# A change to a kernel

A Trainium2 kernel in Tile for eight cores. Each change is traced through the code before it is run; then its result is given, and at the end why.

## The inputs

From the reference program:

~~~python
D_MODEL = 1024
BATCH = 1
SEQ = 128
DEPTH = 2
DEC_BATCH = 1
DEC_SEQ = 512
PAST_LEN = 128
GRID_W = 64
HEAD_DIM = 64
N_Q_HEADS = 8
N_KV_HEADS = 2
Q_PER_KV = N_Q_HEADS // N_KV_HEADS
ATTN_W = N_Q_HEADS * HEAD_DIM
KV_W = N_KV_HEADS * HEAD_DIM
POOL_W = D_MODEL // 4
POOL_GROUPS = 4
POOL_GW = POOL_W // POOL_GROUPS
POOL_WINDOWS = (2, 4, 8, 16)
CONV_W = D_MODEL // 4
CONV_K = 3
N_BRANCH = 3
FFN_HIDDEN = -(-8 * D_MODEL // (3 * 256)) * 256
Q_BLOCK = 128
ROPE_THETA = 10000.0
ROPE_FREQS = HEAD_DIM // 4
EPS = 1e-6
OFF_CB = POOL_W
OFF_CC = OFF_CB + CONV_W
OFF_CH = OFF_CC + CONV_W
OFF_Q = OFF_CH + CONV_W
OFF_K = OFF_Q + ATTN_W
OFF_V = OFF_K + KV_W
OFF_G = OFF_V + KV_W
IN_W = OFF_G + N_BRANCH * D_MODEL
kernel_name = "hybrid_diffusion_pool_conv_gqa_step"
_drawn_inputs = setup_float32
def setup_float32(seed: int = 0) -> dict:
    key = jax.random.key(0)
    ks = jax.random.split(key, 32)
    f = jnp.float32
    n = lambda i, shape, s: jax.random.normal(ks[i], shape, f) * s
    D = D_MODEL
    return {
        'x_prompt': n(0, (BATCH, SEQ, D), 1.0),
        'x_sample': n(1, (DEC_BATCH, DEC_SEQ, D), 1.0),
        'cache_k': n(2, (DEC_BATCH, DEPTH, PAST_LEN, N_KV_HEADS, HEAD_DIM), 1.0),
        'cache_v': n(3, (DEC_BATCH, DEPTH, PAST_LEN, N_KV_HEADS, HEAD_DIM), 1.0),
        'c': n(4, (DEC_BATCH, D), 1.0),
        'c_ctx': n(5, (D,), 1.0),
        'norm1_g': 1.0 + n(6, (DEPTH, D), 0.02),
        'norm2_g': 1.0 + n(7, (DEPTH, D), 0.02),
        'w_ada': n(8, (DEPTH, D, 6 * D), 0.5 * D ** -0.5),
        'b_ada': n(9, (DEPTH, 6 * D), 0.02),
        'w_in': n(10, (DEPTH, D, IN_W), D ** -0.5),
        'w_pool': n(11, (DEPTH, POOL_GROUPS, POOL_GW, POOL_GW), POOL_GW ** -0.5),
        'pool_scale': 1.0 + n(12, (DEPTH, POOL_W), 0.02),
        'conv_w': n(13, (DEPTH, CONV_K, CONV_W), CONV_K ** -0.5),
        'q_norm_g': 1.0 + n(14, (DEPTH, HEAD_DIM), 0.02),
        'k_norm_g': 1.0 + n(15, (DEPTH, HEAD_DIM), 0.02),
        'w_br_pool': n(16, (DEPTH, POOL_W, D), POOL_W ** -0.5),
        'w_br_conv': n(17, (DEPTH, CONV_W, D), CONV_W ** -0.5),
        'w_br_attn': n(18, (DEPTH, ATTN_W, D), ATTN_W ** -0.5),
        'w_o': n(19, (DEPTH, D, D), D ** -0.5),
        'w_gate': n(20, (DEPTH, D, FFN_HIDDEN), D ** -0.5),
        'w_up': n(21, (DEPTH, D, FFN_HIDDEN), D ** -0.5),
        'w_down': n(22, (DEPTH, FFN_HIDDEN, D), FFN_HIDDEN ** -0.5),
        'final_g': 1.0 + n(23, (D,), 0.02),
    }
def setup_float32(seed=0):
    import zlib
    import numpy as np
    out = dict(_drawn_inputs(seed))
    spreads = {}
    factors = {'cache_k': 8.0,
     'cache_v': 8.0,
     'norm1_g': 2.767,
     'norm2_g': 6.676,
     'pool_scale': 8.0,
     'q_norm_g': 8.0,
     'k_norm_g': 7.632,
     'final_g': 8.309}
    for name, (base, spread) in spreads.items():
        noise = np.random.default_rng([zlib.crc32(name.encode()), seed]).standard_normal(out[name].shape)
        drawn = base * np.exp(spread * noise) if base else spread * noise
        out[name] = __import__('jax').numpy.asarray(drawn.astype(out[name].dtype))
    for name, factor in factors.items():
        out[name] = (out[name] * factor).astype(out[name].dtype)
    return out
def setup_inputs():
    return {k: jnp.asarray(v).astype(jnp.bfloat16) for k, v in setup_float32(0).items()}
~~~

## The kernel

This version passes the check below. Parts that the changes do not touch are left out, as marked.

~~~python
from contextlib import ExitStack
import ml_dtypes
import numpy as np
import concourse.bass as bass
import concourse.tile as tile
from concourse import mybir
BF = mybir.dt.bfloat16
F32 = mybir.dt.float32
ACT = mybir.ActivationFunctionType
ALU = mybir.AluOpType
AX = mybir.AxisListType
ALL = ("core_a", "core_b", "hbm")
D = 1024
NT = 640
NP = 128
NS = 512
FF = 352
EPS = 1e-6
CHUNKS = ((0, 256), (256, 640))
CHN = (256, 384)
OFF_CB, OFF_CC, OFF_CH, OFF_Q, OFF_K, OFF_V, OFF_G = 256, 512, 768, 1024, 1536, 1664, 1792
def input_shard_spec():
# ... lines 23 to 47 left out
        def band(L):
            m = np.zeros((L, L), np.float32)
            for t in range(L):
                lo, hi = max(t - w // 2, 0), min(t + w // 2, L)
                m[lo:hi, t] = 1.0 / (hi - lo)
                m[t, t] -= 1.0
            return m
# ... lines 55 to 62 left out
def _rope():
    inv = 10000.0 ** (-np.arange(16, dtype=np.float32) / 16)
    t = np.arange(512)
    row, col = (t // 64).astype(np.float32), (t % 64).astype(np.float32)
    cs = np.zeros((2, 512, 64), np.float32)
    for d in range(64):
        ang = (row if d < 32 else col) * inv[d % 16]
        cs[0, :, d] = np.cos(ang)
        cs[1, :, d] = np.sin(ang) * (-1.0 if d % 32 < 16 else 1.0)
    return cs.reshape(2, 4, 128, 64).transpose(2, 0, 1, 3).copy()
def _const_mats():
    ident = np.eye(128, dtype=np.float32)
    return np.stack([ident, -ident, np.ones((128, 128), np.float32)], 1).astype(ml_dtypes.bfloat16)
def kernel(tc: tile.TileContext, ins: dict, outs: list) -> None:
# ... lines 77 to 81 left out
    PEE = mybir.EngineType.PE
    es = ExitStack()
    with es:
        W = es.enter_context(tc.sbuf_pool(name="weights", bufs=1))
        R = es.enter_context(tc.sbuf_pool(name="recv", bufs=1))
        A = es.enter_context(tc.sbuf_pool(name="acts", bufs=1))
        T = es.enter_context(tc.sbuf_pool(name="tmp", bufs=2))
        PS = es.enter_context(tc.psum_pool(name="ps", bufs=1))
        def mm_tile():
            return PS.tile([128, 512], F32, name="mmps", tag="mm", bufs=4)
        def tr_tile():
            return PS.tile([128, 1024], BF, name="trps", tag="mm", bufs=4)
        def warm(n, cols=384):
            ps = mm_tile()
            for _ in range(n):
                nc.tensor.matmul(ps[:, 0:cols], lhsT=ident, rhs=mats[:].rearrange("p a b -> p (a b)")[:, 0:cols], start=True, stop=True)
        def big_tile():
            return PS.tile([128, 1024], F32, name="bigps", tag="big", bufs=2)
# ... lines 100 to 102 left out
        def ld(**kw):
            if queue[0]:
                o = kw["out"]
                n = int(np.prod(o.shape))
                kw["us"] = max(n * 2 / 330e3, 0.1) if o.shape[-1] >= 256 else max(n / o.shape[-1] * (0.71e-3 if o.shape[-1] <= 64 else 1.42e-3), 0.1)
                pending.append(kw)
            else:
                nc.sync.dma_start(**kw)
        def pumpn(n, after):
            for _ in range(min(n, len(pending))):
                pump(1e-9, after)
        def pump(us, after):
            while pending and us > 0:
                kw = pending.pop(0)
                us -= kw.pop("us")
                i = nc.sync.dma_start(**kw)
                tc.add_manual_dep(i.ins, after.ins.name, mybir.DependencyInfo(mybir.DependencyClass.Sync, mybir.DependencyReason.DATA), reason="load pace")
        xown = A.tile([128, 5, 128], BF, name="xown")
        mats = W.tile([128, 3, 128], BF, name="mats")
        ccol = W.tile([128, 2], BF, name="ccol")
        wadaA = W.tile([128, 2 * D], BF, name="wadaA", tag="wadaA")
        wadaB = W.tile([128, 4 * D], BF, name="wadaB", tag="wadaB")
        wadaC = W.tile([128, 6 * D], BF, name="wadaC", tag="wadaC")
        brow = W.tile([32, 128], BF, name="brow")
# ... lines 127 to 146 left out
        for l in range(2):
            win.append(W.tile([128, 8, 736], BF, name=f"win{l}"))
# ... lines 149 to 152 left out
            wpool.append(W.tile([64, 32], BF, name=f"wpool{l}"))
            pscale.append(W.tile([32, 1], BF, name=f"pscale{l}"))
            cw.append(W.tile([32, 3], BF, name=f"cw{l}"))
            qkg.append(W.tile([128, 2, 64], BF, name=f"qkg{l}"))
            kcn.append(W.tile([128, 64], BF, name=f"kcn{l}"))
            vaug.append(A.tile([128, 6, 65], BF, name=f"vaug{l}"))
            nc.vector.memset(vaug[l][:, :, 64:65], 1.0)
        bands = W.tile([128, 6, 128], BF, name="bands")
        cs = W.tile([128, 2, 4, 64], F32, name="cs")
        def load_in(l, part):
            wv = ins["w_in"][l].rearrange("(k p) n -> p k n", p=128)
            def col(dst, off, n):
                ld(out=win[l][:, :, dst : dst + n], in_=wv[:, :, bass.ds(off, n)])
# ... lines 166 to 180 left out
        def load_qkg(l):
            ld(out=qkg[l][:, 0, :], in_=ins["q_norm_g"][l].unsqueeze(0).broadcast_to((128, 64)))
            ld(out=qkg[l][:, 1, :], in_=ins["k_norm_g"][l].unsqueeze(0).broadcast_to((128, 64)))
        def load_small(l):
            if l:
                load_qkg(l)
            ld(out=kcn[l][:], in_=ins["cache_k"][0, l, :, 0, :])
            ld(out=vaug[l][:, 5, 0:64], in_=ins["cache_v"][0, l, :, 0, :])
            ld(out=wpool[l][:], in_=ins["w_pool"][l, 0])
            ld(out=pscale[l][:], in_=ins["pool_scale"][l].unsqueeze(1))
            with nc.allow_non_contiguous_dma(reason="tiny"):
                ld(out=cw[l][:], in_=ins["conv_w"][l].rearrange("k p -> p k"))
        def load_br(l):
            both = W.tile([128, 2, 8, 128], BF, name=f"wbo{l}", tag=("wbo0", "wadaA")[l])
            wbr[l], wo[l] = both[:, 0], both[:, 1]
            for i, (nm, nch) in enumerate((("w_br_pool", 2), ("w_br_conv", 2), ("w_br_attn", 4))):
                src = ins[nm][l].rearrange("(r c p) n -> c r p n", r=8, p=16)
                for c in range(nch):
                    ld(out=wbr[l][:, (0, 2, 4)[i] + c, :], in_=src[c])
            ld(out=wo[l], in_=ins["w_o"][l].rearrange("(k p) n -> p k n", p=128))
        def load_ffn(l):
            wgu[l] = W.tile([128, 8, 2, FF], BF, name=f"wgu{l}", tag=("wgu0", "wadaC")[l])
            wd[l] = W.tile([128, 3, D], BF, name=f"wd{l}", tag=("wd0", "wadaB")[l])
            for i, nm in enumerate(("w_gate", "w_up")):
                for k in (0, 4):
                    ld(out=wgu[l][:, k : k + 4, i, :], in_=ins[nm][l, k * 128 : (k + 4) * 128].rearrange("(k p) n -> p k n", p=128))
            ld(out=wd[l][:, 0:2, :], in_=ins["w_down"][l, 0:256].rearrange("(k p) n -> p k n", p=128))
            ld(out=wd[l][0:96, 2, :], in_=ins["w_down"][l, 256:352])
# ... lines 209 to 225 left out
        def loads2():
            for i in range(6):
                ld(out=wadaC[:, i * D : (i + 1) * D], in_=ins["w_ada"][1, :, i * D : (i + 1) * D])
            load_in(1, 0)
            load_small(1)
            load_in(1, 1)
            load_br(1)
        mr = [R.tile([128, 8, n], F32, name=f"mr{i}") for i, n in enumerate((4, 8, 12))]
        rb = {}
        for nm in ("br", "mg", "x"):
            rb[nm] = [R.tile([128, 8, CHN[c]], BF, name=f"r_{nm}{c}") for c in range(2)]
        rs = rb["br"]
        rows0 = R.tile([128, 9, 5], F32, name="r_st0")
        rows = [[rows0[:, :, 0:2], rows0[:, :, 2:5]]] + [[R.tile([128, 9, 2 + c], F32, name=f"r_st{w}{c}") for c in range(2)] for w in range(1, 5)]
        kvr = R.tile([128, 2, 8, 128], BF, name="kvr")
        shv = [R.tile([128, 8, n], BF, name=f"shv{i}") for i, n in enumerate((2, 4))]
        shared = [*shv, *mr, *rb["br"], *rb["mg"], *rb["x"], rows0, *sum(rows[1:], []), kvr]
        NSEM = 48
        cc = es.enter_context(tc.collective(replica_groups=groups, shared_outs=[t[:] for t in shared], sems=NSEM))
        sem_i = [0]
        def send(parts, acquire):
            sem = cc.sems[sem_i[0]]
            sem_i[0] += 1
            inc = 0
            for out_ap, in_ap, kw in parts:
                inc += cc.remote_dma_broadcast_einops(out_ap, in_ap, remote_sem=sem, **kw)
            cc.wait_inc(sem, inc, acquire=acquire)
        AG = dict(repeat="R p f -> S p R f")
        A2A = dict(rearrange="R p S f -> S p R f")
        SPLIT = dict(repeat="R (c p) f -> S (R p) c f", sizes=dict(p=16))
        STREAMS = (((0, 128, 0), (128, 256, 1)), ((0, 384, 1),))
        es.enter_context(tc.manual_schedule(engines={PEE, mybir.EngineType.Pool, mybir.EngineType.DVE, mybir.EngineType.Activation}))
        mhalf = W.tile([128, 8], F32, name="mhalf")
# ... lines 259 to 263 left out
        sqt = [A.tile([128, 3, 2, 65], F32, name=f"qsq{c}") for c in range(2)]
        for c in range(2):
            nc.gpsimd.memset(sqt[c][:, :, :, 64:65], 64 * EPS)
        cbs = A.tile([32, NT], BF, name="cbs")
        pbuf = A.tile([32, 644], BF, name="pbuf")
        nc.gpsimd.memset(pbuf[:], 0.0)
        qaug = A.tile([65, NT], BF, name="qaug")
        kaug = A.tile([65, 768], BF, name="kaug")
        nc.gpsimd.memset(kaug[64:65, :], 1.0)
        xres = A.tile([128, NT], F32, name="xres0", tag="xr", bufs=2)
        sq0, xps = [], []
        cth = T.tile([128, 2], F32, name="cth")
        nc.scalar.activation(cth[:], ccol[:], ACT.Tanh, scale=0.5)
        cs1 = T.tile([128, 2], F32, name="cs1")
        nc.vector.tensor_scalar(out=cs1[:], in0=cth[:], scalar1=1.0, scalar2=0.5, op0=ALU.add, op1=ALU.mult)
        sc = W.tile([128, 2], BF, name="sc")
        nc.vector.tensor_tensor(out=sc[:], in0=cs1[:], in1=ccol[:], op=ALU.mult)
        for c, (t0, t1) in enumerate(CHUNKS):
# ... lines 282 to 284 left out
            sq = T.tile([128, 384], BF, name="nsq")
# ... lines 286 to 293 left out
        st0 = T.tile([128, 5], F32, name="st0", bufs=1)
# ... lines 295 to 298 left out
        def mod_part(i, wtile, nw):
            ps = mm_tile()
            for w in range(nw):
                for s_ in range(8):
                    nc.tensor.matmul(ps[:, (s_ * nw + w) * 2 : (s_ * nw + w) * 2 + 2], lhsT=wtile[:, (w * 8 + s_) * 128 : (w * 8 + s_ + 1) * 128], rhs=sc[:], start=True, stop=True)
            sb = W.tile([128, 8, 2 * nw], F32, name=f"mp{i}")
            stash["mp"] = nc.vector.tensor_copy(sb[:].rearrange("p a b -> p (a b)"), ps[:, 0 : 16 * nw])
            send([(mr[i][:], sb[:], A2A)], [mr[i][:]])
        mod_part(0, wadaA, 2)
        pumpn(4, stash["mp"])
        own = W.tile([128, 2, 6, 2], F32, name="own")
        nsc = W.tile([128, 5, 2], F32, name="nsc")
        def mod_finish(i, l, w0, nw):
            o = own[:, l, w0 : w0 + nw, :]
            nc.vector.tensor_reduce(out=o.rearrange("p w s -> p (w s)"), in_=mr[i][:].rearrange("p r c -> p c r"), axis=AX.X, op=ALU.add)
            nc.vector.tensor_tensor(out=o, in0=o, in1=bcol[:, 6 * l + w0 : 6 * l + w0 + nw].unsqueeze(2).broadcast_to((128, nw, 2)), op=ALU.add)
        def set_nsc(ni, l, w, g):
            nc.vector.tensor_scalar(out=nsc[:, ni, :], in0=own[:, l, w, :], scalar1=1.0, scalar2=ng[:, g : g + 1], op0=ALU.add, op1=ALU.mult)
        g1h = W.tile([128, 2, 2], F32, name="g1h")
        g2h = W.tile([128, 2, 2], F32, name="g2h")
        def n_sq(c, xnew, ni, lo=0, hi=None, defer=False):
            hi = CHN[c] if hi is None else hi
            n, t0 = hi - lo, CHUNKS[c][0]
            if ni:
                msg = T.tile([128, n], BF, name=f"nmsg{c}_{n}")
# ... lines 324 to 332 left out
            sq = T.tile([128, 384], BF, name="nsq")
# ... lines 334 to 338 left out
        def n_stat(c, ni, lo=0, hi=None, pieces=None):
            hi = CHN[c] if hi is None else hi
            ja, jb = lo // 128, hi // 128
            ps = mm_tile()
            for j in range(ja, jb):
                p0 = lo if pieces is None else max(p for p in pieces if p <= j * 128)
                sq = stash["sq", c, p0]
                nc.tensor.matmul(ps[:, j - ja : j - ja + 1], lhsT=sq[:, j * 128 - p0 : (j + 1) * 128 - p0], rhs=ones[:, 0:1], start=True, stop=True)
            st = T.tile([128, jb - ja], F32, name=f"nst{jb - ja}")
            nc.vector.tensor_copy(st[:], ps[:, 0 : jb - ja])
            send([(rows[ni][c][:, 0:8, ja:jb], st[:], AG)], [rows[ni][c][:, 0:8, ja:jb]])
        def n_recv(c, ni, lo=0, hi=None):
            hi = CHN[c] if hi is None else hi
            ja, jb = lo // 128, hi // 128
            r0 = T.tile([128, jb - ja], F32, name=f"nr0{c}_{jb - ja}")
            nc.vector.tensor_reduce(out=r0[:], in_=rows[ni][c][:, :, ja:jb].rearrange("p r j -> p j r"), axis=AX.X, op=ALU.add)
            r1 = T.tile([128, jb - ja], F32, name=f"nr1{c}_{jb - ja}")
            nc.gpsimd.tensor_tensor(out=r1[:], in0=r0[:], in1=mhalf[:, 0 : jb - ja], op=ALU.pow)
            stash["r1", c, lo] = r1
            if ni < 4:
                hl = T.tile([128, 2, jb - ja], BF, name=f"nhl{c}")
                nc.gpsimd.tensor_copy(hl[:, 0, :], r1[:])
                nc.gpsimd.tensor_tensor(out=hl[:, 1, :], in0=r1[:], in1=hl[:, 0, :], op=ALU.subtract)
                stash["hl", c] = hl
        def n_bc(c):
            hl = stash["hl", c]
            ps = big_tile()
            for j in range(CHN[c] // 128):
                for i in range(2):
                    nc.tensor.matmul(ps[:, j * 128 : (j + 1) * 128], lhsT=hl[:, i, j : j + 1].broadcast_to((128, 128)), rhs=ident, start=(i == 0), stop=(i == 1))
            return ps
        def n_scale(c):
            ps = n_bc(c)
            r2 = T.tile([128, CHN[c]], F32, name=f"r2_{c}", bufs=1)
            nc.scalar.copy(r2[:], ps[:, 0 : CHN[c]])
            stash["r2", c] = r2
        def n_apply(c, xnew, ni, l, shw):
            n, t0 = CHN[c], CHUNKS[c][0]
            ps = n_bc(c)
            tmp = T.tile([128, 384], F32, name="ntmp", tag="f32", bufs=6)
            nc.vector.tensor_tensor(out=tmp[:, 0:n], in0=xnew[:, t0 : t0 + n], in1=ps[:, 0:n], op=ALU.mult)
            msg = T.tile([128, n], BF, name=f"nmsg{c}")
            for lo, hi, s_ in STREAMS[c]:
                if s_ == 1:
                    stash["act"] = nc.vector.tensor_scalar(out=msg[:, lo:hi], in0=tmp[:, lo:hi], scalar1=nsc[:, ni, s_ : s_ + 1], scalar2=own[:, l, shw, s_ : s_ + 1], op0=ALU.mult, op1=ALU.add)
                else:
                    stash["act"] = nc.scalar.activation(msg[:, lo:hi], tmp[:, lo:hi], ACT.Identity, scale=nsc[:, ni, s_ : s_ + 1], bias=own[:, l, shw, s_ : s_ + 1])
            send([(rb["x"][c][:], msg[:], AG)], [rb["x"][c][:]])
        bffn = [W.tile([128, 3, 2, 2], F32, name=f"bffn{l}") for l in range(2)]
        bffh = [W.tile([128, 3, 2], F32, name=f"bffh{l}") for l in range(2)]
        bzB = W.tile([128, 2, 256], F32, name="bzB")
        bcv = W.tile([128, 2], F32, name="bcv")
        bgt = W.tile([128, 3, 2], F32, name="bgt")
        def sh_send(i, l, ws):
            o = W.tile([128, 2 * len(ws)], BF, name=f"sho{i}")
            for a, w in enumerate(ws):
                nc.vector.tensor_copy(o[:, 2 * a : 2 * a + 2], own[:, l, w, :])
            send([(shv[i][:], o[:], AG)], [shv[i][:]])
        def bias_ffn(l):
            rhs = shv[0] if l == 0 else shv[1]
            o = 0 if l == 0 else 2
            ps = mm_tile()
            for i, m in enumerate((128, 128, 96)):
                for g in range(2):
                    for k in range(8):
                        nc.tensor.matmul(ps[0:m, i * 4 + 2 * g : i * 4 + 2 * g + 2], lhsT=wgu[l][:, k, g, i * 128 : i * 128 + m], rhs=rhs[:, k, o : o + 2], start=(k == 0), stop=(k == 7))
            pv = ps[:, 0:12].rearrange("p (i g s) -> p i g s", i=3, g=2)
            for a, b, m in ((0, 2, 128), (2, 3, 96)):
                nc.vector.tensor_copy(bffn[l][0:m, a:b], pv[0:m, a:b])
                nc.vector.tensor_scalar(out=bffh[l][0:m, a:b, :], in0=bffn[l][0:m, a:b, 0, :], scalar1=0.5, scalar2=None, op0=ALU.mult)
        def bias_z1():
            ps = mm_tile()
            for bl in range(2):
                for k in range(8):
                    nc.tensor.matmul(ps[:, 2 * bl : 2 * bl + 2], lhsT=win[1][:, k, bl * 128 : (bl + 1) * 128], rhs=shv[1][:, k, 0:2], start=(k == 0), stop=(k == 7))
            zf = W.tile([128, 4], F32, name="bzf")
            nc.vector.tensor_copy(zf[:], ps[:, 0:4])
            zhl = W.tile([128, 2, 4], BF, name="bzhl")
            nc.gpsimd.tensor_copy(zhl[:, 0, :], zf[:])
            nc.gpsimd.tensor_tensor(out=zhl[:, 1, :], in0=zf[:], in1=zhl[:, 0, :], op=ALU.subtract)
            stash["zhl"] = zhl
        def bias_z2():
            zhl = stash["zhl"]
            ps = mm_tile()
            for s_ in range(2):
                for bl in range(2):
                    for i in range(2):
                        nc.tensor.matmul(ps[:, s_ * 256 + bl * 128 : s_ * 256 + (bl + 1) * 128], lhsT=zhl[:, i, 2 * bl + s_ : 2 * bl + s_ + 1].broadcast_to((128, 128)), rhs=ident, start=(i == 0), stop=(i == 1))
            nc.scalar.copy(bzB[:].rearrange("p s f -> p (s f)"), ps[:])
        def bias_in():
            ps = mm_tile()
            for b in range(3):
                for k in range(8):
                    nc.tensor.matmul(ps[:, 2 * b : 2 * b + 2], lhsT=win[1][:, k, 352 + b * 128 : 480 + b * 128], rhs=shv[1][:, k, 0:2], start=(k == 0), stop=(k == 7))
            for k in range(8):
                nc.tensor.matmul(ps[0:96, 6:8], lhsT=win[1][:, k, 256:352], rhs=shv[1][:, k, 0:2], start=(k == 0), stop=(k == 7))
            nc.vector.tensor_scalar(out=bgt[:].rearrange("p b s -> p (b s)"), in0=ps[:, 0:6], scalar1=0.5, scalar2=None, op0=ALU.mult)
            nc.vector.tensor_copy(bcv[0:96, :], ps[0:96, 6:8])
# ... lines 437 to 440 left out
        bcol = W.tile([128, 32], F32, name="bcol")
        nc.vector.tensor_copy(bcol[:], ps[:, 0:32])
        ng = W.tile([128, 5], F32, name="ng")
# ... lines 444 to 447 left out
        def layer_consts(l, eng):
            gq = A.tile([128, 2, 64], F32, name=f"gq{l}")
            eng.tensor_scalar(out=gq[:], in0=qkg[l][:], scalar1=8.0, scalar2=None, op0=ALU.mult)
            gw = A.tile([128, 2, 64], F32, name="gw")
# ... lines 452 to 455 left out
            tabc = A.tile([128, 4, 2, 64], F32, name="tabc")
            tabs = A.tile([128, 4, 2, 64], F32, name="tabs")
# ... lines 458 to 463 left out
        def layer_consts2(l, eng):
            cwf = A.tile([32, 3], F32, name=f"cwf{l}")
            eng.tensor_copy(cwf[:], cw[l][:])
            dgc = T.tile([32, 3, 32], BF, name="dgc")
            for i in range(3):
                eng.tensor_scalar(out=dgc[:, i, :], in0=ident[0:32, 0:32], scalar1=cwf[:, i : i + 1], scalar2=None, op0=ALU.mult)
            pscf = A.tile([32, 1], F32, name=f"pscf{l}")
            eng.tensor_copy(pscf[:], pscale[l][:])
            dgcs.append(dgc); pscfs.append(pscf)
# ... lines 473 to 482 left out
        L = {}
        def proj(l, c, lo, m):
            ps = mm_tile()
            for k in range(8):
                nc.tensor.matmul(ps[0:m, 0 : CHN[c]], lhsT=win[l][:, k, lo : lo + m], rhs=h[c][:, k, :], start=(k == 0), stop=(k == 7))
            return ps
        def start_layer(l):
            L["gt"] = A.tile([128, 3, NT], F32, name="gt")
            L["ut"] = A.tile([128, 5, 64], BF, name="ut")
            L["mx"] = A.tile([128, 5], BF, name="mx")
            L["ao"] = A.tile([64, NT], BF, name="ao")
            L["cvo"] = A.tile([32, NT], BF, name="cvo")
            L["pooled"] = A.tile([64, NT], BF, name="pooled")
            L["pso"] = A.tile([32, NT], BF, name="poolo")
        def cache_k(l):
            ps = tr_tile()
            nc.tensor.transpose(ps[0:64, 0:128], kcn[l][:], ident)
            nc.vector.tensor_copy(kaug[0:64, 640:768], ps[0:64, 0:128])
# ... lines 501 to 513 left out
        def Z_ev1(l, c, mid=None):
# ... lines 515 to 519 left out
            else:
                zs = T.tile([128, 3, 256], F32, name="zs", bufs=1)
# ... lines 522 to 528 left out
            y1 = T.tile([128, 3, 128], F32, name="y1", tag="f32", bufs=6)
            y2 = T.tile([128, 3, 128], F32, name="y2", tag="f32", bufs=6)
            tb = j0 + js - 1
            qss = T.tile([128, 6], F32, name="qss")
            def red():
                nc.vector.tensor_reduce(out=qss[:, 0 : 2 * nt], in_=sq[:, 0:nt, :, :].rearrange("p j a f -> p (j a) f"), axis=AX.X, op=ALU.add)
# ... lines 535 to 543 left out
            qrs = T.tile([128, 3, 2], F32, name="qrs")
# ... lines 545 to 555 left out
        def Z_ev2(l, c):
            nt = CHN[c] // 128
            y1, qrs = L["zz", c]
            qk = T.tile([128, 3, 2, 64], BF, name="qk")
            nc.vector.tensor_tensor(
                out=qk[:, 0:nt], in0=y1[:, 0:nt, :].rearrange("p j (a f) -> p j a f", a=2),
                in1=qrs[:, 0:nt, :].unsqueeze(3).broadcast_to((128, nt, 2, 64)), op=ALU.mult,
            )
            L["qk", c] = qk
        def TR(l, c):
            t0, t1 = CHUNKS[c]
            n, nt = t1 - t0, (t1 - t0) // 128
            qk = L["qk", c]
            for a, dst, eng in ((0, qaug, nc.vector.tensor_copy), (1, kaug, nc.scalar.copy)):
                tp = tr_tile()
                for j in range(nt):
                    nc.tensor.transpose(tp[0:64, j * 128 : (j + 1) * 128], qk[:, j, a, :], ident)
                stash["tr"] = eng(dst[0:64, t0:t1], tp[0:64, 0:n])
        def KV(l):
            kvm = A.tile([128, 128], BF, name="kvm")
            nc.gpsimd.tensor_copy(kvm[:, 0:64], L["qk", 0][:, 0, 1, :])
            nc.gpsimd.tensor_copy(kvm[:, 64:128], vaug[l][:, 0, 0:64])
            send([(kvr[:, l, :, :], kvm[:], AG)], [kvr[:, l, :, :]])
            for hd in range(2):
                nc.sync.dma_start(out=outs[2][0, l, :, hd, :], in_=kvr[:, l, 4 * hd, 0:64])
                nc.sync.dma_start(out=outs[3][0, l, :, hd, :], in_=kvr[:, l, 4 * hd, 64:128])
        def CV_mm(l, c):
            L["psc", c] = proj(l, c, 256, 96)
        def CV_ev(l, c):
            CV_pr(l, c)
            CV_ev2(l, c)
        def CV_pr(l, c):
            if l:
                pr = T.tile([128, 384], F32, name="cpr", tag="f32", bufs=6)
                nc.vector.tensor_tensor(out=pr[0:96, 0 : CHN[c]], in0=L["psc", c][0:96, 0 : CHN[c]], in1=stash["r2", c][0:96, :], op=ALU.mult)
                L["pr", c] = pr
        def CV_ev2(l, c):
# ... lines 593 to 595 left out
            chs = T.tile([128, 384], F32, name="chs", tag="f32", bufs=6)
# ... lines 597 to 608 left out
        def CV_late(l, c):
            t0 = CHUNKS[c][0]
            off = {0: 1, 1: 3}
            if l == 0:
                psc, chs = L["cvl", c]
                for lo, hi, s_ in STREAMS[c]:
                    nc.vector.tensor_tensor(out=pbuf[:, t0 + lo + off[s_] : t0 + hi + off[s_]], in0=psc[32:64, lo:hi], in1=chs[32:64, lo:hi], op=ALU.mult)
            else:
                pr, chs = L["cvl", c]
                for lo, hi, s_ in STREAMS[c]:
                    nc.vector.scalar_tensor_tensor(out=pbuf[:, t0 + lo + off[s_] : t0 + hi + off[s_]], in0=pr[32:64, lo:hi], scalar=bcv[32:64, s_ : s_ + 1], in1=chs[32:64, lo:hi], op0=ALU.add, op1=ALU.mult)
        def CONV(l):
            dgc = dgcs[l]
            for c, (t0, t1) in enumerate(CHUNKS):
                ps = mm_tile()
                for lo, hi, s_ in STREAMS[c]:
                    o = t0 + lo + 2 * s_
                    for i in range(3):
                        nc.tensor.matmul(ps[0:32, lo:hi], lhsT=dgc[:, i, :], rhs=pbuf[:, o + i : o + i + hi - lo], start=(i == 0), stop=(i == 2))
                nc.vector.tensor_tensor(out=L["cvo"][:, t0:t1], in0=ps[0:32, 0 : t1 - t0], in1=cbs[:, t0:t1], op=ALU.mult)
# ... lines 629 to 642 left out
        def POOL2(l):
            pooled, pso = L["pooled"], L["pso"]
            for c, (t0, t1) in enumerate(CHUNKS):
                ps = mm_tile()
                nc.tensor.matmul(ps[0:32, 0 : t1 - t0], lhsT=wpool[l][:], rhs=pooled[:, t0:t1], start=True, stop=True)
                nc.scalar.activation(pso[:, t0:t1], ps[0:32, 0 : t1 - t0], ACT.Copy, scale=pscfs[l][:, 0:1])
        def PCSEND(l):
            for c, (t0, t1) in enumerate(CHUNKS):
                send(
                    [(rb["br"][c][:, 0:2, :], L["pso"][:, t0:t1], SPLIT), (rb["br"][c][:, 2:4, :], L["cvo"][:, t0:t1], SPLIT)],
                    [rb["br"][c][:, 0:4, :]],
                )
        def G_mm(l, b, c, k0=0, k1=8):
            if k0 == 0:
                L["psg", b, c] = mm_tile()
            ps = L["psg", b, c]
            for k in range(k0, k1):
                nc.tensor.matmul(ps[:, 0 : CHN[c]], lhsT=win[l][:, k, 352 + b * 128 : 480 + b * 128], rhs=h[c][:, k, :], start=(k == 0), stop=(k == 7))
        def G(l, b, c):
            G_mm(l, b, c)
            G_ev(l, b, c)
        def G_ev(l, b, c):
            G_ev1(l, b, c)
            G_ev2(l, b, c)
        def G_ev1(l, b, c):
            if l:
                gr = T.tile([128, 384], F32, name="ggr", tag="f32", bufs=6)
                nc.vector.tensor_tensor(out=gr[:, 0 : CHN[c]], in0=L["psg", b, c][:, 0 : CHN[c]], in1=stash["r2", c][:], op=ALU.mult)
                L["gr", b, c] = gr
        def G_ev2(l, b, c):
            t0, t1 = CHUNKS[c]
            psg = L["psg", b, c]
            if l == 0:
                stash["act"] = nc.scalar.activation(L["gt"][:, b, t0:t1], psg[:, 0 : CHN[c]], ACT.Tanh, scale=0.5)
            else:
                gr = L["gr", b, c]
                for lo, hi, s_ in STREAMS[c]:
                    stash["act"] = nc.scalar.activation(L["gt"][:, b, t0 + lo : t0 + hi], gr[:, lo:hi], ACT.Tanh, scale=0.5, bias=bgt[:, b, s_ : s_ + 1])
        def SMAX(j):
            big = big_tile()
            q = qaug[0:64, j * 128 : (j + 1) * 128]
            if j == 0:
                nc.tensor.matmul(big[:, 0:128], lhsT=q, rhs=kaug[0:64, 0:128], start=True, stop=True)
                nk = 128
            else:
                nc.tensor.matmul(big[:, 0:512], lhsT=q, rhs=kaug[0:64, 128:640], start=True, stop=True)
                nc.tensor.matmul(big[:, 512:640], lhsT=q, rhs=kaug[0:64, 640:768], start=True, stop=True)
                nk = 640
            nc.vector.tensor_reduce(out=L["mx"][:, j : j + 1], in_=big[:, 0:nk], axis=AX.X, op=ALU.max)
        def NEGM(c):
            t0, t1 = CHUNKS[c]
            ps = mm_tile()
            for j in range(t0 // 128, t1 // 128):
                nc.tensor.matmul(ps[0:1, j * 128 - t0 : (j + 1) * 128 - t0], lhsT=L["mx"][:, j : j + 1], rhs=nident, start=True, stop=True)
            (nc.vector.tensor_copy if c else nc.scalar.copy)(qaug[64:65, t0:t1], ps[0:1, 0 : t1 - t0])
        def ST(l, c):
            if c == 0:
# ... lines 700 to 704 left out
                pt = T.tile([128, 768], BF, name="pta", bufs=1)
# ... lines 706 to 709 left out
            else:
                pt = T.tile([128, 5, 384], BF, name="ptb", bufs=1)
# ... lines 712 to 718 left out
        def PV(l, c):
# ... lines 720 to 732 left out
            rl = T.tile([128, 3], F32, name="rl")
            nc.vector.reciprocal(rl[:, 0:nt], pvv[:, 0:nt, 64])
            aot = T.tile([128, 3, 64], BF, name="aot")
            nc.vector.tensor_tensor(out=aot[:, 0:nt, :], in0=pvv[:, 0:nt, 0:64], in1=rl[:, 0:nt].unsqueeze(2).broadcast_to((128, nt, 64)), op=ALU.mult)
            L["aot", c] = aot
        def TA(l, c):
            t0, t1 = CHUNKS[c]
            aot = L["aot", c]
            tp = tr_tile()
            for j in range((t1 - t0) // 128):
                nc.tensor.transpose(tp[0:64, j * 128 : (j + 1) * 128], aot[:, j, :], ident)
            nc.vector.tensor_copy(L["ao"][:, t0:t1], tp[0:64, 0 : t1 - t0])
            send([(rb["br"][c][:, 4:8, :], L["ao"][:, t0:t1], SPLIT)], [rb["br"][c][:, 4:8, :]])
        def M01(l, c):
# ... lines 747 to 749 left out
            for b, (k0, k1) in enumerate(((0, 2), (2, 4))):
# ... lines 751 to 753 left out
                m = T.tile([128, 384], F32, name=f"mrg{b}", tag="f32", bufs=6)
# ... lines 755 to 758 left out
        def M2(l, c):
            t0, t1 = CHUNKS[c]
            n = CHN[c]
            psb = mm_tile()
            for k in range(4, 8):
                nc.tensor.matmul(psb[:, 0:n], lhsT=wbr[l][:, k, :], rhs=rb["br"][c][:, k, :], start=(k == 4), stop=(k == 7))
            m = T.tile([128, 384], F32, name="mrg2", tag="f32", bufs=6)
            nc.vector.scalar_tensor_tensor(out=m[:, 0:n], in0=L["gt"][:, 2, t0:t1], scalar=1.0, in1=psb[:, 0:n], op0=ALU.add, op1=ALU.mult)
            mg = T.tile([128, n], BF, name=f"mg{c}")
            nc.vector.tensor_tensor(out=mg[:], in0=L["acc", c][:, 0:n], in1=m[:, 0:n], op=ALU.add)
            send([(rb["mg"][c][:], mg[:], AG)], [rb["mg"][c][:]])
        def O_mm(l, c):
            ps = mm_tile()
            for k in range(8):
                nc.tensor.matmul(ps[:, 0 : CHN[c]], lhsT=wo[l][:, k, :], rhs=rb["mg"][c][:, k, :], start=(k == 0), stop=(k == 7))
            L["pso", c] = ps
        def O_ev(l, c):
            t0, t1 = CHUNKS[c]
            ps = L["pso", c]
            for lo, hi, s_ in STREAMS[c]:
                nc.vector.scalar_tensor_tensor(out=L["x2"][:, t0 + lo : t0 + hi], in0=ps[:, lo:hi], scalar=g1h[:, l, s_ : s_ + 1], in1=L["xres"][:, t0 + lo : t0 + hi], op0=ALU.mult, op1=ALU.add)
            n_sq(c, L["x2"], 1 + 2 * l)
        MS = (128, 128, 96)
        def F(l, c, i, mid=None, pre=None, lo=0, hi=None):
            hi = CHN[c] if hi is None else hi
            n, m = hi - lo, MS[i]
            if i == 0:
                L["hid", c, lo] = T.tile([128, 3, 384], BF, name="hid")
            psg, psu = mm_tile(), mm_tile()
            for k in range(8):
                nc.tensor.matmul(psg[0:m, 0:n], lhsT=wgu[l][:, k, 0, i * 128 : i * 128 + m], rhs=rb["x"][c][:, k, lo:hi], start=(k == 0), stop=(k == 7))
            if mid is not None:
                mid()
            for k in range(8):
                nc.tensor.matmul(psu[0:m, 0:n], lhsT=wgu[l][:, k, 1, i * 128 : i * 128 + m], rhs=rb["x"][c][:, k, lo:hi], start=(k == 0), stop=(k == 7))
            if pre is not None:
                pre()
            if i == 0:
                F_late()
            r2 = stash["r2", c]
            parts = [(max(a, lo) - lo, min(b_, hi) - lo, s_) for a, b_, s_ in STREAMS[c] if max(a, lo) < min(b_, hi)]
            gr, th, ur = (T.tile([128, 384], F32, name=nm, tag="f32", bufs=6) for nm in ("fgr", "fth", "fur"))
            nc.vector.tensor_tensor(out=gr[0:m, 0:n], in0=psg[0:m, 0:n], in1=r2[0:m, lo:hi], op=ALU.mult)
            for a, b_, s_ in parts:
                stash["act"] = nc.scalar.activation(th[0:m, a:b_], gr[0:m, a:b_], ACT.Tanh, scale=0.5, bias=bffh[l][0:m, i, s_ : s_ + 1])
            for a, b_, s_ in parts:
                nc.scalar.activation(gr[0:m, a:b_], gr[0:m, a:b_], ACT.Identity, bias=bffn[l][0:m, i, 0, s_ : s_ + 1])
            F_late()
            nc.vector.tensor_tensor(out=ur[0:m, 0:n], in0=psu[0:m, 0:n], in1=r2[0:m, lo:hi], op=ALU.mult)
            L["late"] = (l, i, m, n, parts, L["hid", c, lo], gr, th, ur)
        def F_late():
            if L.get("late") is None:
                return
            l, i, m, n, parts, hid, gr, th, ur = L["late"]
            L["late"] = None
            nc.vector.scalar_tensor_tensor(out=th[0:m, 0:n], in0=th[0:m, 0:n], scalar=1.0, in1=gr[0:m, 0:n], op0=ALU.add, op1=ALU.mult)
            for a, b_, s_ in parts:
                nc.vector.scalar_tensor_tensor(out=hid[0:m, i, a:b_], in0=ur[0:m, a:b_], scalar=bffn[l][0:m, i, 1, s_ : s_ + 1], in1=th[0:m, a:b_], op0=ALU.add, op1=ALU.mult)
        def DN(l, c, o0, o1, lo=0, hi=None, per=None):
            hi = CHN[c] if hi is None else hi
            n = hi - lo
            if o0 == 0 and lo == 0:
                L["part", c] = A.tile([128, 8, CHN[c]], BF, name=f"part{c}")
            part, hid = L["part", c][:, :, lo:hi], L["hid", c, lo]
            per = 512 // n if per is None else per
            pss = {o: ((o - o0) // per, (o - o0) % per) for o in range(o0, o1)}
            tl = [mm_tile() for _ in range((o1 - o0 + per - 1) // per)]
            for ii in ((0, 1), (2,)) if per == 1 else ((0, 1, 2),):
                for o in range(o0, o1):
                    for i in ii:
                        m = MS[i]
                        t_, q_ = pss[o]
                        nc.tensor.matmul(tl[t_][:, q_ * n : q_ * n + n], lhsT=wd[l][0:m, i, o * 128 : (o + 1) * 128], rhs=hid[0:m, i, 0:n], start=(i == 0), stop=(i == 2))
            for t_, t in enumerate(tl):
                oa = o0 + t_ * per
                ob = min(oa + per, o1)
                L["alt"] = L.get("alt", 0) + 1
                (nc.scalar.copy if L["alt"] % 2 else nc.vector.tensor_copy)(part[:, oa:ob, :], t[:, 0 : (ob - oa) * n].rearrange("p (o n) -> p o n", n=n))
            if o1 == 8:
                send([(rs[c][:, :, lo:hi], part, A2A)], [rs[c][:, :, lo:hi]])
        def RSUM_mm(l, c, lo=0, hi=None):
            hi = CHN[c] if hi is None else hi
            pss = mm_tile()
            for k in range(8):
                nc.tensor.matmul(pss[:, 0 : hi - lo], lhsT=ident, rhs=rs[c][:, k, lo:hi], start=(k == 0), stop=(k == 7))
            L["rsp", c, lo] = pss
        def RSUM_ev(l, c, lo=0, hi=None, defer=False):
            hi = CHN[c] if hi is None else hi
            t0 = CHUNKS[c][0]
            pss = L["rsp", c, lo]
            for a, b, s_ in STREAMS[c]:
                a, b = max(a, lo), min(b, hi)
                if a < b:
                    nc.vector.scalar_tensor_tensor(out=L["xn"][:, t0 + a : t0 + b], in0=pss[:, a - lo : b - lo], scalar=g2h[:, l, s_ : s_ + 1], in1=L["x2"][:, t0 + a : t0 + b], op0=ALU.mult, op1=ALU.add)
            n_sq(c, L["xn"], 2 + 2 * l, lo, hi, defer)
        def OUT(c, lo=0, hi=None):
            hi = CHN[c] if hi is None else hi
            base = lo if lo >= 256 else 0
            r1 = stash["r1", c, base]
            for jj in range(lo // 128, hi // 128):
                j = CHUNKS[c][0] // 128 + jj
                rr = r1[:, jj - base // 128 : jj - base // 128 + 1]
                yt = yts[:, j * D : (j + 1) * D]
                for hf in range(2):
                    pf = tr_tile()
                    for k in range(4):
                        nc.tensor.transpose(pf[:, k * 128 : (k + 1) * 128], rb["x"][c][:, 4 * hf + k, jj * 128 : (jj + 1) * 128], ident)
                    if hf == 0:
                        nc.scalar.activation(yt[:, 0:512], pf[:, 0:512], ACT.Copy, scale=rr)
                    else:
                        nc.vector.tensor_scalar(out=yt[:, 512:1024], in0=pf[:, 0:512], scalar1=rr, scalar2=None, op0=ALU.mult)
                if j == 0:
                    nc.sync.dma_start(out=outs[0][0], in_=yt)
                else:
                    nc.sync.dma_start(out=outs[1][0, (j - 1) * 128 : j * 128, :], in_=yt)
        L["xres"] = xres
        for l in range(2):
            a, b = 0, 1
            start_layer(l)
            if l:
                cache_k(l)
            Z_mm(l, 0)
            if l == 0:
                Z_ev1(l, 0)
                CV_mm(l, 0)
                cache_k(l)
                Z_ev2(l, 0)
                CV_ev(l, 0)
                layer_consts2(0, nc.vector)
                CV_late(l, 0)
                pumpn(12, stash["cv"])
                Z_mm(l, 1, 0, 1)
                TR(l, 0)
                Z_mm(l, 1, 1, 3)
                Z_ev1(l, 1)
                G(l, 0, 0)
                G(l, 1, 0)
                G(l, 2, 0)
                KV(l)
                CV_mm(l, 1)
                Z_ev2(l, 1)
                TR(l, 1)
                pumpn(4, stash["tr"])
                SMAX(0)
                POOL1(l)
                CV_ev(l, 1)
                SMAX(1)
                G_mm(l, 0, 1, 0, 2)
                SMAX(2)
                G_mm(l, 0, 1, 2, 4)
                NEGM(0)
                SMAX(3)
                G_mm(l, 0, 1, 4, 6)
                ST(l, 0)
                pumpn(3, stash["e0"])
                SMAX(4)
                G_mm(l, 0, 1, 6, 8)
                G_ev(l, 0, 1)
                PV(l, 0)
                mod_part(1, wadaB, 4)
                NEGM(1)
                G_mm(l, 1, 1, 0, 2)
                POOL2(l)
                TA(l, 0)
                CV_late(l, 1)
                ST(l, 1)
                CONV(l)
                PCSEND(l)
                G_mm(l, 1, 1, 2, 4)
                PV(l, 1)
                M01(l, 0)
                TA(l, 1)
                M2(l, 0)
                mod_finish(1, 0, 2, 4)
                sh_send(0, 0, (3,))
                set_nsc(1, 0, 4, 2)
                nc.vector.tensor_scalar(out=g1h[:, 0, :], in0=own[:, 0, 2, :], scalar1=0.5, scalar2=None, op0=ALU.mult)
                nc.vector.tensor_scalar(out=g2h[:, 0, :], in0=own[:, 0, 5, :], scalar1=0.5, scalar2=None, op0=ALU.mult)
                G_mm(l, 1, 1, 4, 8)
                G_ev(l, 1, 1)
                M01(l, 1)
                G(l, 2, 1)
            else:
                RSUM_mm(0, 1)
                n_scale(0)
                CV_mm(l, 0)
                Z_ev1(l, 0, mid=lambda: RSUM_ev(0, 1))
                L["xres"] = L["xn"]
                G_mm(l, 0, 0)
                Z_ev2(l, 0)
                CV_ev(l, 0)
                n_stat(1, 2)
                G_ev1(l, 0, 0)
                TR(l, 0)
                G_ev2(l, 0, 0)
                CV_late(l, 0)
                G(l, 1, 0)
                pump(99.0, stash["act"])
                G(l, 2, 0)
                n_recv(1, 2)
                KV(l)
                Z_mm(l, 1)
                n_scale(1)
                Z_ev1(l, 1)
                CV_mm(l, 1)
                G_mm(l, 0, 1)
                G_mm(l, 1, 1, 0, 4)
                CV_pr(l, 1)
                Z_ev2(l, 1)
                TR(l, 1)
                SMAX(0)
                POOL1(l)
                SMAX(1)
                G_mm(l, 1, 1, 4, 6)
                SMAX(2)
                G_mm(l, 1, 1, 6, 8)
                G_ev1(l, 0, 1)
                NEGM(0)
                SMAX(3)
                G_mm(l, 2, 1, 0, 2)
                ST(l, 0)
                CV_ev2(l, 1)
                SMAX(4)
                G_mm(l, 2, 1, 2, 4)
                PV(l, 0)
                G_mm(l, 2, 1, 4, 6)
                NEGM(1)
                TA(l, 0)
                POOL2(l)
                G_ev1(l, 1, 1)
                ST(l, 1)
                CV_late(l, 1)
                CONV(l)
                PCSEND(l)
                G_ev2(l, 0, 1)
                G_ev2(l, 1, 1)
                PV(l, 1)
                M01(l, 0)
                TA(l, 1)
                M2(l, 0)
                G_mm(l, 2, 1, 6, 8)
                G_ev(l, 2, 1)
                M01(l, 1)
            M2(l, 1)
            L["x2"] = A.tile([128, NT], F32, name="x2res")
            if l == 0:
                loads2()
                load_ffn(1)
            if l:
                bias_ffn(l)
            warm(2)
            O_mm(l, 0)
            O_ev(l, 0)
            if l == 0:
                bias_ffn(l)
            warm(2)
            n_stat(0, 1 + 2 * l)
            warm(2)
            O_mm(l, 1)
            O_ev(l, 1)
            n_recv(0, 1 + 2 * l)
            F(l, 0, 0, mid=lambda: n_stat(1, 1 + 2 * l), pre=lambda: n_scale(0))
            n_recv(1, 1 + 2 * l)
            pump(5.0, stash["act"])
            F(l, 0, 1)
            pump(4.0, stash["act"])
            F(l, 0, 2)
            pump(3.0, stash["act"])
            lastp = dict(lo=0, hi=256) if l else {}
            F(l, b, 0, mid=lambda: n_scale(b), **lastp)
            if l == 0:
                mod_part(2, wadaC, 6)
            DN(l, a, 0, 4)
            DN(l, a, 4, 8)
            F(l, b, 1, **lastp)
            L["xn"] = A.tile([128, NT], F32, name=f"xres{l + 1}", tag="xr", bufs=2)
            if l == 0:
                mod_finish(2, 1, 0, 6)
                sh_send(1, 1, (0, 3))
                layer_consts(1, nc.gpsimd)
                layer_consts2(1, nc.gpsimd)
                set_nsc(2, 1, 1, 1)
                set_nsc(3, 1, 4, 3)
                nc.vector.tensor_scalar(out=g1h[:, 1, :], in0=own[:, 1, 2, :], scalar1=0.5, scalar2=None, op0=ALU.mult)
                nc.vector.tensor_scalar(out=g2h[:, 1, :], in0=own[:, 1, 5, :], scalar1=0.5, scalar2=None, op0=ALU.mult)
                F(l, b, 2)
                RSUM_mm(l, a)
                RSUM_ev(l, a)
                F_late()
                bias_z1()
                pump(4.6, stash["act"])
                n_stat(a, 2 + 2 * l)
                DN(l, b, 0, 3)
                DN(l, b, 3, 6)
                n_recv(a, 2 + 2 * l)
                DN(l, b, 6, 8)
                bias_in()
                bias_z2()
        yts = W.tile([128, 8, 736], BF, name="yts", tag="win1")[:].rearrange("p a b -> p (a b)")
        p1, p2 = (0, 256), (256, 384)
        F(1, 1, 2, lo=0, hi=256)
        RSUM_mm(1, 0)
        F_late()
        RSUM_ev(1, 0)
        F(1, 1, 0, lo=256, hi=384)
        DN(1, 1, 0, 4, *p1)
        n_stat(0, 4)
        DN(1, 1, 4, 8, *p1)
        F(1, 1, 1, lo=256, hi=384)
        F(1, 1, 2, lo=256, hi=384)
        n_recv(0, 4)
        OUT(0, 0, 128)
        F_late()
        RSUM_mm(1, 1, *p1)
        RSUM_ev(1, 1, *p1)
        DN(1, 1, 0, 4, *p2)
        DN(1, 1, 4, 8, *p2)
        n_stat(1, 4, *p1)
        OUT(0, 128, 256)
        n_recv(1, 4, *p1)
        RSUM_mm(1, 1, *p2)
        RSUM_ev(1, 1, *p2)
        n_stat(1, 4, *p2)
        OUT(1, 0, 128)
        OUT(1, 128, 256)
        n_recv(1, 4, *p2)
        OUT(1, 256, 384)
~~~

## The check

Each version is built for the chip and then run in the instruction-level simulator with its race detector on. The run must end, and the outputs must be finite and agree with the reference within bounds. A version can fail by a data race, a semaphore race, a deadlock, NaN or inf, wrong values, a read of memory that it has not written, or a refusal by the build. The simulator fills memory that was never written with NaN and refuses most reads of bytes that still belong to an earlier tile. Tile gives a tile its slot at its first write; tiles of one tag take their slots in the order in which the code first writes them, while other ready work may be reordered; a deadlock over slots is found when the kernel is built.

## Change 1, to the kernel above

~~~diff
--- before.py
+++ after.py
@@ -1046,13 +1046,13 @@
                 RSUM_ev(l, a)
                 F_late()
                 bias_z1()
+                bias_in()
                 pump(4.6, stash["act"])
                 n_stat(a, 2 + 2 * l)
                 DN(l, b, 0, 3)
                 DN(l, b, 3, 6)
                 n_recv(a, 2 + 2 * l)
                 DN(l, b, 6, 8)
-                bias_in()
                 bias_z2()
         yts = W.tile([128, 8, 736], BF, name="yts", tag="win1")[:].rearrange("p a b -> p (a b)")
         p1, p2 = (0, 256), (256, 384)
@@ -1067,14 +1067,13 @@
         F(1, 1, 1, lo=256, hi=384)
         F(1, 1, 2, lo=256, hi=384)
         n_recv(0, 4)
-        OUT(0, 0, 128)
         F_late()
         RSUM_mm(1, 1, *p1)
         RSUM_ev(1, 1, *p1)
         DN(1, 1, 0, 4, *p2)
         DN(1, 1, 4, 8, *p2)
         n_stat(1, 4, *p1)
-        OUT(0, 128, 256)
+        OUT(0, 0, 256)
         n_recv(1, 4, *p1)
         RSUM_mm(1, 1, *p2)
         RSUM_ev(1, 1, *p2)
~~~

### Trace

1. The diff, in order:
 - Layer 0 tail: `bias_in()` moves from after `DN(l, b, 6, 8)` to just after `bias_z1()`, ahead of `pump(4.6, stash["act"])`. It touches `win[1]` columns 256:736, `shv[1]`, one `mm` tile (4 slots), `bgt` and `bcv`.
 - Tail: `OUT(0, 0, 128)` after `n_recv(0, 4)` is removed.
 - Tail: `OUT(0, 128, 256)` becomes `OUT(0, 0, 256)`. It touches `yts`, `rb["x"][0]`, `r1` and `tr_tile` in tag `mm`.

2. Does the later `OUT` read a replaced scale? With `lo=0`, `base` is 0 and `r1` is `stash["r1", 0, 0]`, set by `n_recv(0, 4)`. The next receive, `n_recv(1, 4, *p1)`, uses another key and the name `nr11_2`. Trips `jj=0,1` take columns 0 and 1 of a two-column tile. That is in bounds.

3. Is `rb["x"][0]` overwritten before the later read? The sends between the two positions belong to c=1: `RSUM_ev(1, 1, *p1)`, `DN(1, 1, ...)` and `n_stat(1, 4, *p1)`. None names `rb["x"][0]`. In the merged call, j=0 writes `yts` columns 0:1024 to `outs[0]`, and j=1 writes 1024:2048 to `outs[1]` rows 0:128. Both output blocks are still written once.

4. Does `yts` collide with `win1`? It shares the tag, and its first write moves later. Every `win[1]` reader, `bias_in` included, is traced earlier. The slot passes on after those readers.

5. Can the `mm` ring stall? Each merged trip takes two `tr_tile`s, evacuated at once by `activation` and `tensor_scalar`. Pending across the call there is no held `RSUM_mm` tile: p1 was evacuated and p2 comes later. In the moved `bias_in`, the tile is read by two VectorE operations directly. The preceding `RSUM_mm` tile was consumed by `RSUM_ev`. The ring advances.

6. Is `shv[1]` ready? `sh_send(1, 1, (0, 3))` precedes, with `acquire` on `shv[1]`, and `bias_z1` reads the same `[:, k, 0:2]`.

7. Are the `win[1]` columns written by then? `bias_z1` reads 0:256. `bias_in` reads `352 + b * 128 : 480 + b * 128`, hence up to 736, and 256:352. The writers are `ld` calls from `load_in(1, 0)` and `load_in(1, 1)`. With `queue[0]` set, `ld` only appends to `pending`; the DMA exists only once `pump` pops it. The body of `load_in` beyond `col`, and the state of `queue`, are left out.

8. Costs by the printed formula. Each `wadaC` piece: 131072·2/330e3 = 0.794, six give 4.77. A `col` has 1024 rows: 0.727 for width ≤64, 1.454 for width 128. Four 64-wide Z blocks are 2.91, three 32-wide conv blocks 2.18, three gate blocks 4.36, if cut as the operand widths suggest. `load_small(1)` is seven entries of 0.1. Through `load_in(1, 1)` this is 14.92.

9. Pops before the moved call, supposing `pending` empty at `loads2()` and gates last. `pump(5.0)`: six `wadaC` leave 0.23, so one Z block goes too. `pump(4.0)`: three Z blocks leave 1.82, seven small loads leave 1.12, two conv blocks end it. `pump(3.0)`: the last conv leaves 2.27, gate 0 leaves 0.82, gate 1 ends it. Gate 2 stays in `pending`.

10. Does another split help? Conv in part 0: `pump(4.0)` takes three Z and three conv; `pump(3.0)` takes the small loads and two gates; gate 2 remains again. Leftovers from earlier queues would only delay it further. An order with gates in part 0 could have them loaded, but that order is not visible.

11. Consequence: `bias_in` at `b=2` reads columns 608:736 before their DMA is created. Tile tracks dependencies from traced accesses, so the later DMA is ordered after this read as a write-after-read, not before it. The matmul consumes never-written bytes, and `bgt[:, 2, :]` would feed the layer 1 gate. Formerly `pump(4.6)` stood between: gate 2 costs 1.454 and is its first pop.

12. Weighing: the `OUT` merge closes. The moved bias read loses the load that `pump(4.6)` issues, on every schedule, provided the unseen `load_in` queues the gates after Z and small loads. The forecast is a read of never-written `win1` columns, which the simulator may show as NaN.

Verdict before the run: it reads memory that it has not written, or goes out of bounds (chance of passing: 20 in 100).

### Result

The version read memory that it had not written, or went out of bounds.

~~~text
concourse.bass_interp.WorkerFailure: Worker process crashed during simulation: 1 (exit code 1), 2 (exit code 1), 3 (exit code 1), 4 (exit code 1), 5 (exit code 1), 6 (exit code 1), 8 (exit code 1)
Worker 1 raised RuntimeError: Attempt to read data for sbuf tensor win1_139 (id: 20) accessed memory that's uninitialized
(The other workers' errors are in this exception's `raised`, and on stderr.)
~~~

## Trying a fix

Step 11 found it. The uninitialized `win1_139` in worker 1's message is `win[1]`, which the moved `bias_in()` reads before `pump(4.6, stash["act"])` issues its last load, likely the third gate block. The call belongs directly after that pump; the `OUT` merge stays.

~~~diff
--- before.py
+++ after.py
@@ -1047,6 +1047,6 @@
                 F_late()
                 bias_z1()
+                pump(4.6, stash["act"])
                 bias_in()
-                pump(4.6, stash["act"])
                 n_stat(a, 2 + 2 * l)
                 DN(l, b, 0, 3)
~~~

No pump lies between `pump(4.6, stash["act"])` and the old place of `bias_in()`, so every load that preceded the passing version's read now precedes this one. TensorE may wait there for a load, but that load waits on an earlier `activation`, so no cycle is seen. The `mm` tile is read out at once by two VectorE operations. The remaining risk is send ordering around the merged `OUT`, which the first fault may have hidden. Chance of passing: 91 in 100.

The patched version passed the check.

The run confirms that `bias_in()` directly behind the pump finds its columns written, and that this place and the merged `OUT(0, 0, 256)` pass together; it does not show which block was late, a guess at the left-out `load_in`. The patched version was not run on a chip. The patch cures the fault. It gives up only the place ahead of the pump; the call still precedes `n_stat` and the three `DN` calls.

## Why change 1 failed

Dependencies are taken from the accesses in trace order, so a load created after a read can only be held behind that read. While `queue[0]` is set, `ld` creates no DMA; `pump` does, and in the kernel before the change `pump(4.6, stash["act"])` stood ahead of `bias_in()`.

A chip would be harmed too (not run): the matmul would take stale SBUF bytes into `bgt` or `bcv`, and so into layer 1's gate or convolution biases.

The trace in hindsight. The forecast was right, and by the right cause. Step 11 decided it. Recounted, step 8's total of 14.92 holds, and with step 9's assumed order the three pumps stop where that step says, leaving the third gate block in `pending`.

Steps 7 to 11 rested in part on the left-out body of `load_in`, the state of `queue` and an empty `pending` before `loads2()`; the result confirms that part of what was read from `win1` was unwritten, not which part. The trace named no second fault. The patched version keeps the merged `OUT(0, 0, 256)`, which bears out steps 2 to 4 and the `OUT` part of step 5 for the check. It also runs `bias_in()` ahead of `n_stat` and the `DN` calls, so step 5's claim that the ring advances and step 6's about `shv[1]` held there, behind the pump; the place ahead of the pump was not tested apart from the fault.

To carry over. When a reader moves across a call that issues queued loads, count which entries have been popped before its new place: in this kernel `ld` with `queue[0]` set writes nothing until `pump` creates the DMA.
